# A change to a kernel

A Trainium2 kernel in raw Bass. Each change is traced through the code before it is run; then its result is given, and at the end why.

## The inputs

From the reference program:

~~~python
D_MODEL = 1024
BATCH = 1
SEQ = 256
DEPTH = 2
HEAD_DIM = 64
N_MIX_HEADS = D_MODEL // HEAD_DIM
CONV_WIDTH = D_MODEL // 4
CONV_GROUPS = CONV_WIDTH // HEAD_DIM
RET_HEADS = (N_MIX_HEADS - CONV_GROUPS) // 2
MOBA_HEADS = N_MIX_HEADS - CONV_GROUPS - RET_HEADS
RET_WIDTH = RET_HEADS * HEAD_DIM
MOBA_WIDTH = MOBA_HEADS * HEAD_DIM
IN_COLS = 4 * RET_WIDTH + 3 * MOBA_WIDTH + 3 * CONV_WIDTH
CONV_K = 3
RET_CHUNK = 128
MOBA_BLOCK = 256
MOBA_TOPK = 3
MOBA_Q_CHUNK = 16
REL_BUCKETS = 32
REL_MAX_DIST = 128
ROPE_BASE = 10000.0
D_FF = 256 * ((8 * D_MODEL // 3 + 255) // 256)
DN_ALPHA = (2.0 * DEPTH) ** 0.25
DN_BETA = (8.0 * DEPTH) ** -0.25
LN_EPS = 1e-5
F32 = jnp.float32
CTX_LEN = 256
GRID_W = 64
N_Q_HEADS = 8
N_KV_HEADS = 2
GQA_GROUP = N_Q_HEADS // N_KV_HEADS
Q_WIDTH = N_Q_HEADS * HEAD_DIM
KV_WIDTH = N_KV_HEADS * HEAD_DIM
CONV_WIDTH_2 = D_MODEL - Q_WIDTH
CONV_KERNEL = 31
IN_COLS_2 = Q_WIDTH + 2 * KV_WIDTH + 2 * CONV_WIDTH_2
Q_BLOCK = 128
def setup_inputs(seed=0):
    out = dict(first_inputs(seed))
    for name, value in second_inputs(seed + 1).items():
        if name != "x":
            out[name + "_2"] = value
    return out
def setup_inputs(seed=0):
    import zlib
    import numpy as np
    out = dict(_drawn_inputs(seed))
    spreads = {}
    factors = {'rel_bias': 3.522,
     'q_gain_2': 8.0,
     'k_gain_2': 8.0,
     'conv_b_2': 3.861,
     'ln_g_2': 4.602,
     'ln_b_2': 5.14,
     'beta_attn_2': 5.265,
     'beta_conv_2': 5.383,
     'final_g_2': 2.825}
    for name, (base, spread) in spreads.items():
        noise = np.random.default_rng([zlib.crc32(name.encode()), seed]).standard_normal(out[name].shape)
        drawn = base * np.exp(spread * noise) if base else spread * noise
        out[name] = __import__('jax').numpy.asarray(drawn.astype(out[name].dtype))
    for name, factor in factors.items():
        out[name] = (out[name] * factor).astype(out[name].dtype)
    return out
~~~

## The kernel

This version passes the check below. Parts that the changes do not touch are left out, as marked.

~~~python
from contextlib import ExitStack
import concourse.bass as bass
import numpy as np
from concourse import mybir
F32 = mybir.dt.float32
I32 = mybir.dt.int32
U32 = mybir.dt.uint32
ALU = mybir.AluOpType
ACT = mybir.ActivationFunctionType
AX = mybir.AxisListType.X
P = 128
D = 1024
# ... lines 13 to 17 left out
RET_H, MOBA_H = 6, 6
# ... lines 19 to 21 left out
FT = FF // P
# ... lines 23 to 32 left out
EH, EK, TOPK = 8, 128, 16
PICKS = EH * TOPK
N_EXP = EK * EK
LOW = -3.0e38
RING = 8
# ... lines 38 to 72 left out
class Count:
    def __init__(self):
        self.n, self.reg, self.per = 0, 0, 0
# ... lines 76 to 78 left out
    def value(self):
        return self.n if self.per == 0 else self.n + self.reg * self.per
    def enter(self, reg, per):
        self.reg, self.per, self.start = reg, per, self.n
    def leave(self, rounds):
        assert self.n - self.start == self.per, (self.n - self.start, self.per)
        self.n = self.start + self.per * rounds
        self.per = 0
def program(nc, A, out):
    with ExitStack() as ctx:
# ... lines 89 to 97 left out
        row_landed = [sem(f"row_landed{i}") for i in range(RING)]
# ... lines 99 to 134 left out
        catT_ready = sem("catT_ready")
# ... lines 136 to 143 left out
        conv_done = sem("conv_done")
# ... lines 145 to 150 left out
        dots_ready = sem("dots_ready")
        gelu_ready = sem("gelu_ready")
# ... lines 153 to 156 left out
        rel_dram = nc.dram_tensor("rel_dram", (MOBA_H, 2 * S - 1), F32, kind="Internal")
        bias_dram = nc.dram_tensor("bias_dram", (P, MOBA_H * 3 * P), F32, kind="Internal").ap()
# ... lines 159 to 171 left out
        ROWS = sbuf("ROWS", [P, RING, D])
        H = sbuf("H", [P, TT, D])
        ACC = sbuf("ACC", [P, TT, D])
        PROD = sbuf("PROD", [P, D])
        IDX = sbuf("IDX", [P, TT, PICKS], I32)
        IDXS = sbuf("IDXS", [P, 2, RING2], I32)
        WGT = sbuf("WGT", [P, TT, PICKS])
        DOT = sbuf("DOT", [P, TT, PICKS])
# ... lines 180 to 184 left out
        COEF = sbuf("COEF", [P, TT, PICKS])
# ... lines 186 to 223 left out
        BESIDE = (lambda k: ROWS[:, k, :], row_landed, RING)
        ALONE = (lambda k: W[:, k // 4, (k % 4) * D:(k % 4 + 1) * D], row_landed2, RING2)
        def gather_rows(pool, ring, table, src, n0, n=PICKS):
            slot, landed, size = ring
            with pool.Fori(0, n // (2 * size)) as e:
                for half in range(2):
                    pool.wait_ge(rows_used, e * 2 * size + n0 + half * size + 1)
                    nc.gpsimd.tensor_copy(IDXS[:, half, 0:size], src(e * 2 + half)).then_inc(idx_copied, 1)
                    for k in range(size):
                        pool.wait_ge(rows_used, e * 2 * size + n0 + half * size + k + 1)
                        pool.sem_inc(gather_issued, 1)
                        if k == 0:
                            pool.wait_ge(idx_copied, e * 2 + n0 // size + half + 1)
                            pool.sem_inc(gather_issued, 1)
                        nc.gpsimd.indirect_dma_start(
                            slot(k), None, tables[table], bass.IndirectOffsetOnAxis(IDXS[:, half, k:k + 1], 0),
                        ).then_inc(landed[k], 16)
        def dot_step(dve, ring, h, k, n, before):
            slot, landed, size = ring
            dve.wait_ge(landed[k], (n + before) * 16 + 16)
            nc.vector.tensor_tensor_reduce(slot(k), slot(k), h, 1.0, 0.0, ALU.mult, ALU.add,
                                           DOTS[:, k:k + 1]).then_inc(rows_used, 1)
        def dots_out(dve, ring, dots, n, link):
            size = ring[2]
            dve.wait_ge(rows_used, n * size + 2 * size)
            link(nc.vector.tensor_copy(dots, DOTS[:, 0:size]))
        def dot_round(dve, ring, h, dots, n, before, link):
            for k in range(ring[2]):
                dot_step(dve, ring, h, k, n, before)
            dots_out(dve, ring, dots, n, link)
        def sum_round(dve, ring, acc, coef, n, before):
            slot, landed, size = ring
            for k in range(size):
                dve.wait_ge(landed[k], (n + before) * 16 + 16)
                dve.wait_ge(rows_used, n * size + size + k)
                nc.vector.scalar_tensor_tensor(acc, slot(k), coef(k), acc, ALU.mult, ALU.add).then_inc(rows_used, 1)
# ... lines 260 to 296 left out
        with ExitStack() as ph:
            SCR = sbuf("SCR", [16, P], at=ph)
            SCS = sbuf("SCS", [16, P], at=ph)
            REL = sbuf("REL", [REL_BUCKETS + 1, MOBA_H], at=ph)
            BUCK = sbuf("BUCK", [REL_BUCKETS + 1, 2 * S - 1], at=ph)
            RELT = sbuf("RELT", [MOBA_H, 2 * S - 1], at=ph)
            HANK = sbuf("HANK", [P, MOBA_H, 3 * P], at=ph)
            BIAS = sbuf("BIASS", [P, MOBA_H, 3 * P], at=ph)
            with nc.Block() as block:
                groups = Groups()
                @block.tensor
                def _(pe):
# ... lines 309 to 317 left out
                    nc.tensor.matmul(PS[0:MOBA_H, b, 0:2 * S - 1], REL[:], BUCK[:], start=True,
# ... lines 319 to 322 left out
                    for h in range(MOBA_H):
# ... lines 324 to 338 left out
                def _(act):
# ... lines 340 to 342 left out
                    nc.scalar.copy(RELT[:], PS[0:MOBA_H, 1, 0:2 * S - 1]).then_inc(act_step, 1)
# ... lines 344 to 346 left out
                    for h in range(MOBA_H):
                        for first, n, o in ((P, P, 0), (0, 2 * P, P)):
                            src = bass.AP(rel_dram, h * (2 * S - 1) + first, [[1, P], [1, n]])
                            act.dma_start(HANK[:, h, o:o + n], src).then_inc(late_rows_loaded, 16)
                    mod_act(act, groups, 0)
                    for h in range(MOBA_H):
                        act.wait_ge(groups_done, groups.of("bias", h))
                        nc.scalar.copy(BIAS[:, h, :], PS[:, groups.at["bias", h, "bank"], 0:3 * P]).then_inc(score_read, 1)
                    act.wait_ge(score_read, MOBA_H)
# ... lines 356 to 371 left out
        def stream_buffers(ph, latent):
# ... lines 373 to 375 left out
            B["T1"] = PROD[:, 0:TT * 320].rearrange("p (t n) -> p t n", t=TT)
# ... lines 377 to 404 left out
            B["J"] = sbuf("J", [P, 2, PICKS], U32, at=ph)
            B["JF"] = sbuf("JF", [P, 2, PICKS], at=ph)
            B["EI"] = sbuf("EI", [P, 2 + TT, PICKS], at=ph)
# ... lines 408 to 414 left out
        def stream_pe(pe, groups, B, latent):
# ... lines 416 to 500 left out
            transposes(pe, banks, groups, "yT", lambda t, k: B["Y"][:, t, k * P:(k + 1) * P], 4, catT_ready, 0)
            pe.wait_ge(catT_ready, 2)
            for half in range(2):
# ... lines 504 to 514 left out
                if half == 0:
                    pe.wait_ge(merged_ready, 2)
                    transposes(pe, banks, groups, "oT", lambda t, k: B["O"][:, t, k * P:(k + 1) * P], 4, catT_ready, 2)
                    pe.wait_ge(catT_ready, 4)
# ... lines 519 to 583 left out
        def stream_act(act, groups, B, l, latent):
# ... lines 585 to 644 left out
            for name, k0, beta in (("yT", 4, TAPS2 + 2), ("oT", 0, TAPS2 + 1)):
                for j in range(2):
# ... lines 647 to 650 left out
                    ins.then_inc(catT_ready, 1)
# ... lines 652 to 679 left out
        def stream_dve(dve, link, groups, B, SRC, l, latent):
# ... lines 681 to 691 left out
            def sum_squares(src, width, n=TT):
                i = cur["stat"] % 2
                for t in range(n):
                    ins = nc.vector.tensor_tensor_reduce(PROD[:, 0:width], src(t), src(t), 1.0, 0.0, ALU.mult,
# ... lines 696 to 748 left out
            if latent:
                for h in range(KVH):
                    nc.vector.tensor_copy(B["KT"][:, h, 0:S], KTC[:].rearrange("p l h s -> p (l h) s")[:, bass.ds(l * KVH + h, 1), :].rearrange("p o s -> p (o s)"))
                link(nc.vector.tensor_copy(B["V"][:, 0:TT, :], VC[:].rearrange("p l t n -> p l (t n)")[:, bass.ds(l, 1), :].rearrange("p o n -> p (o n)").rearrange("p (t n) -> p t n", t=TT)))
            dve.sem_inc(rot_ready, 1)
# ... lines 754 to 915 left out
        with ExitStack() as ph:
            PROJ = sbuf("PROJ1", [P, TT, QKV1], at=ph)
            DEC = sbuf("DEC", [P, RET_H, 3 * P], at=ph)
            BIAS = sbuf("BIAS", [P, MOBA_H, 3 * P], at=ph)
            PP = sbuf("PP", [P, 4 * 3 * P], at=ph)
            CF = sbuf("CF", [P, 6 * S], at=ph)
# ... lines 922 to 925 left out
            NM = sbuf("NM1", [P, 2 * MOBA_H], at=ph)
            SUM = sbuf("SUM1", [P, 2, 2 * MOBA_H], at=ph)
# ... lines 928 to 941 left out
            APAD = CF[:, 0:4 * (S + 2)].rearrange("p (i j s) -> p i j s", i=2, j=2)
            HC = PP[:, 0:1024].rearrange("p (i j s) -> p i j s", i=2, j=2)
            HG = [PP[:, 1024:1536].rearrange("p (j s) -> p j s", j=2), PROJ[:, 0, 2048:2560].rearrange("p (j s) -> p j s", j=2)]
            PAIRS = FT // 2
# ... lines 946 to 949 left out
            V_ROUNDS = PICKS // RING
            with nc.Fori(0, L) as l:
                with nc.Block() as block:
                    groups = Groups()
                    taken = {}
                    @block.tensor
                    def _(pe):
# ... lines 957 to 985 left out
                        for h in range(RET_H + 1):
                            if h < RET_H:
# ... lines 988 to 1003 left out
                        for i in range(MOBA_H + 2):
                            if i < MOBA_H:
# ... lines 1006 to 1011 left out
                            if 1 <= i <= MOBA_H:
# ... lines 1013 to 1030 left out
                        transposes(pe, banks, groups, "yT", lambda t, k: YR[:, t, k * P:(k + 1) * P], 3, catT_ready, 0)
                        pe.wait_ge(merged_ready, 2)
                        transposes(pe, banks, groups, "oT", lambda t, k: YM[:, t, k * P:(k + 1) * P], 3, catT_ready, 2)
                        pe.wait_ge(catT_ready, 4)
# ... lines 1035 to 1076 left out
                        with pe.Fori(0, (PAIRS - 3) // 2) as it:
                            for i in (2, 3):
                                up(i, i % 2, it * 2)
                                down(i - 1, (i - 1) % 2, it * 2)
                        taken["per"] = groups.n - at_loop
                        groups.n += taken["per"] * ((PAIRS - 3) // 2 - 1)
                        up(PAIRS - 1, 0, 0)
                        down(PAIRS - 2, 1, 0)
                        down(PAIRS - 1, 0, 0, last=True)
                    @block.sync
                    def _(sp):
# ... lines 1088 to 1094 left out
                            load(c)
                        sp.dma_start(DEC[:].rearrange("p h n -> p (h n)"), A["decay"]).then_inc(consts_loaded, 16)
                        sp.dma_start(BIAS[:].rearrange("p h n -> p (h n)"), bias_dram).then_inc(consts_loaded, 16)
                        for c in range(4, 10):
                            sp.wait_ge(groups_done, groups.of(*last[c - 4]))
                            load(c)
                        up_v = A["w_up"].rearrange("l (k p) (h f n) -> l f h p k n", p=P, h=2, n=2 * P)[l]
                        down_v = A["w_down"].rearrange("l (f j p) n -> l f p j n", p=P, j=2)[l]
                        def load_up(i, r):
                            for half in range(2):
                                sp.dma_start(wslot(r, DK, 512)[:, :, half * 2 * P:(half + 1) * 2 * P], up_v[i, half]
                                             ).then_inc(up_loaded[r], 16)
                        def load_down(i, r):
                            sp.dma_start(wslot(2 + r, 2, D), down_v[i]).then_inc(down_loaded[r], 16)
                        sp.wait_ge(groups_done, groups.of("u", 3))
                        load_down(0, 0)
                        sp.wait_ge(groups_done, groups.of("u", 5))
                        load_down(1, 1)
                        sp.wait_ge(groups_done, groups.of("ms", MOBA_H - 1))
                        for i, name in enumerate(("ln1_g", "ln1_b")):
                            sp.dma_start(PROJ[:, i, 0:D], A[name].rearrange("(o l) n -> l o n", o=1)[l].to_broadcast([P, D])
                                         ).then_inc(late_rows_loaded, 16)
                        sp.wait_ge(groups_done, groups.of("mix", 0, 1))
                        load_up(0, 0)
                        sp.wait_ge(groups_done, groups.of("mix", 1, 1))
                        load_up(1, 1)
                        for i, name in enumerate(("ln2_g", "ln2_b")):
                            sp.dma_start(PROJ[:, i, D:2 * D], A[name].rearrange("(o l) n -> l o n", o=1)[l].to_broadcast([P, D])
                                         ).then_inc(rows_loaded, 16)
                        per = taken["per"]
                        sp.wait_ge(groups_done, groups.of("up", 0, 1))
                        load_up(2, 0)
                        sp.wait_ge(groups_done, groups.of("down", 0))
                        load_down(2, 0)
                        with sp.Fori(0, (PAIRS - 3) // 2) as it:
                            sp.wait_ge(groups_done, it * per + groups.of("up", 1, 1))
                            load_up(it * 2 + 3, 1)
                            sp.wait_ge(groups_done, it * per + groups.of("down", 1))
                            load_down(it * 2 + 3, 1)
                            sp.wait_ge(groups_done, it * per + groups.of("up", 2, 1))
                            load_up(it * 2 + 4, 0)
                            sp.wait_ge(groups_done, it * per + groups.of("down", 2))
                            load_down(it * 2 + 4, 0)
                        sp.wait_ge(rows_used, RING + 2 * PICKS)
                        sp.dma_start(cs_dram[l], PROD[:]).then_inc(stored, 16)
                        sp.wait_ge(stored, 16)
                    @block.scalar
                    def _(act):
                        def bank(*name):
                            act.wait_ge(groups_done, groups.of(*name))
                            return groups.at[name + ("bank",)]
                        for j in range(DK // 2):
                            b = bank("xT", j)
                            nc.scalar.copy(XT[:, 2 * j:2 * j + 2, :].rearrange("p k s -> p (k s)"), PS[:, b, :]).then_inc(xT_ready, 1)
                        for c, (o, n) in enumerate(PROJ_CH):
                            for t in range(TT):
                                b = bank("proj", c, t)
                                nc.scalar.copy(PROJ[:, t, o:o + n], PS[:, b, 0:n]).then_inc(proj_ready, 1)
                        for j in range(6):
                            b = bank("u", j)
                            nc.scalar.copy(CONV[:, j, :], PS[:, b, 0:S]).then_inc(conv_in_ready, 1)
                        act.wait_ge(proj_ready, TT * NPC)
                        nc.scalar.activation(PROJ[:, :, RG:RG + RW], PROJ[:, :, RG:RG + RW], ACT.Silu).then_inc(silu_ready, 1)
                        act.wait_ge(rot_ready, 1)
                        for j in range(3):
                            b = bank("mqk", j)
                            nc.scalar.copy(MT(2 * j), PS[:, b, 0:S])
                            nc.scalar.copy(MT(2 * j + 1), PS[:, b, S:2 * S]).then_inc(qkT_ready, 1)
                        for j in range(3):
                            b = bank("rqk", j)
                            nc.scalar.copy(RT[:, 2 * j:2 * j + 2, :].rearrange("p k s -> p (k s)"), PS[:, b, :]).then_inc(qkT_ready, 1)
                        root(act, TT * RET_H, 0, 1.0 / HD, 0)
                        for i in range(MOBA_H):
                            act.wait_ge(max_ready, i + 1)
                            nc.scalar.activation(PR[:, i % 2, 0:P], PR[:, i % 2, 0:P], ACT.Exp, bias=NM[:, 2 * i:2 * i + 1],
                                                 accum_out=SUM[:, 0, i:i + 1])
                            nc.scalar.activation(PR[:, i % 2, P:3 * P], PR[:, i % 2, P:3 * P], ACT.Exp, bias=NM[:, 2 * i + 1:2 * i + 2],
                                                 accum_out=SUM[:, 0, MOBA_H + i:MOBA_H + i + 1]).then_inc(probs_ready, 1)
                        for name, k0 in (("yT", 0), ("oT", 3)):
                            for j in range(2):
# ... lines 1175 to 1186 stand in the diff
                            if i >= 2:
                                act.wait_ge(conv_done, i + lap)
                            nc.scalar.copy(APAD[:, r, :, 2:2 + S], PS[:, 2 * r, :].rearrange("p (j s) -> p j s", j=2)).then_inc(up_read, 1)
                            act.wait_ge(conv_done, i + 2 + lap)
                            nc.scalar.activation(HC[:, r], HC[:, r], ACT.Gelu).then_inc(gelu_done, 1)
                        act.wait_ge(conv_done, 1)
                        hidden(0, 0, 0, 0)
                        hidden(1, 1, 0, 0)
                        with act.Fori(0, (PAIRS - 3) // 2) as it:
                            hidden(2, 0, it * 2, it * per)
                            hidden(3, 1, it * 2, it * per)
                        hidden(PAIRS - 1, 0, 0, 0)
                        root(act, TT, 2, 1.0, 0)
                    @block.vector
                    def _(dve):
                        link = dve_chain(dve)
                        dve.sem_inc(rows_used, RING)
                        link(nc.vector.tensor_copy(PROD[:], H[:].rearrange("p t d -> p (t d)")[:, bass.ts(l, D)]))
                        link(nc.vector.tensor_copy(COEF[:, 1, :], WGT[:].rearrange("p t d -> p (t d)")[:, bass.ts(l, PICKS)]))
                        nc.vector.tensor_scalar(ALPHAI[:], ident, ALPHA, None, ALU.mult)
                        link(nc.vector.memset(GP[:, :, 0:2], 0.0))
# ... lines 1208 to 1214 stand in the diff
                        link.count.leave(EARLY)
                        taken["dots"] = EARLY * RING
                        def dots(n):
                            for _ in range(n):
                                e, k = divmod(taken["dots"], RING)
                                dot_step(dve, BESIDE, PROD[:], k, e, before)
                                if k == RING - 1:
                                    dots_out(dve, BESIDE, DOT[:, 0, e * RING:(e + 1) * RING], e, link)
                                taken["dots"] += 1
                        dve.wait_ge(proj_ready, TT * NPC)
                        cos, sin = (angles(c).to_broadcast([P, TT, 12, 32]) for c in (C_COS1, C_SIN1))
                        qk = PROJ[:, :, 0:2 * RW].rearrange("p t (h d) -> p t h d", h=12)
                        qr = QROT.rearrange("p t (h d) -> p t h d", h=12)
                        for half, (f1, f2, op) in enumerate(((cos, sin, ALU.subtract), (sin, cos, ALU.add))):
                            nc.vector.tensor_tensor(T1, qk[:, :, :, 0:32], f1, ALU.mult)
                            link(nc.vector.tensor_tensor(T2, qk[:, :, :, 32:64], f2, ALU.mult))
                            ins = nc.vector.tensor_tensor(qr[:, :, :, half * 32:half * 32 + 32], T1, T2, op)
                            if half == 0:
                                link(ins)
                        ins.then_inc(rot_ready, 1)
                        dve.wait_ge(conv_in_ready, 6)
                        dve.wait_ge(rot_ready, 1)
                        link(nc.vector.tensor_tensor(GP[:, :, 2:2 + S], CONV[:, 2:4, :], CONV[:, 4:6, :], ALU.mult))
                        for k in range(3):
                            for j in range(2):
                                tap = COLS[:, 3 * FT + 2 * k + j:3 * FT + 2 * k + j + 1]
                                if k == 0:
                                    ins = nc.vector.tensor_scalar(CT[:, 6 + j, :], GP[:, j, 0:S], tap, None, ALU.mult)
                                else:
                                    ins = nc.vector.scalar_tensor_tensor(CT[:, 6 + j, :], GP[:, j, k:k + S], tap, CT[:, 6 + j, :], ALU.mult, ALU.add)
                            link(ins)
                        nc.vector.tensor_tensor(CT[:, 6:8, :], CT[:, 6:8, :], CONV[:, 0:2, :], ALU.mult).then_inc(conv_ready, 1)
                        dve.wait_ge(consts_loaded, 32)
                        for h in range(RET_H):
                            dve.wait_ge(groups_done, groups.of("rs", h))
                            if h >= 2:
# ... lines 1251 to 1257 stand in the diff
                        def spread(ap):
                            return ap.rearrange("p (t h o) -> p t h o", t=TT, o=1).to_broadcast([P, TT, RET_H, HD])
                        raw = PS[:, 4:6, 0:RW].rearrange("p t (h d) -> p t h d", h=RET_H)
                        yr = YR.rearrange("p t (h d) -> p t h d", h=RET_H)
                        link(nc.vector.tensor_reduce(NM[:, 0:12].rearrange("p (t h) -> p t h", t=TT), raw, AX, ALU.add))
                        link(nc.vector.tensor_scalar(NM[:, 0:12], NM[:, 0:12], 1.0 / HD, None, ALU.mult))
                        link(nc.vector.tensor_tensor(yr, raw, spread(NM[:, 0:12]), ALU.subtract))
                        link(nc.vector.tensor_tensor(SQ, YR, YR, ALU.mult))
                        nc.vector.tensor_reduce(st[:, 0, 0:12].rearrange("p (t h) -> p t h", t=TT),
                                                SQ.rearrange("p t (h d) -> p t h d", h=RET_H), AX, ALU.add).then_inc(stat_ready, 1)
                        def scores(i):
                            dve.wait_ge(groups_done, groups.of("ms", i))
                            if i >= 2:
                                dve.wait_ge(groups_done, groups.of("pT", i - 2))
                            ins = nc.vector.scalar_tensor_tensor(PR[:, i % 2, :], PS[:, groups.at["ms", i, "bank"], 0:3 * P], HD ** -0.5,
                                                                 BIAS[:, i, :], ALU.mult, ALU.add)
                            ins.then_inc(act_in_ready, 1)
                            dve.wait_ge(act_in_ready, i + 1)
                            nc.vector.tensor_reduce(NM[:, 2 * i:2 * i + 1], PR[:, i % 2, 0:P], AX, ALU.max, negate=True)
                            nc.vector.tensor_reduce(NM[:, 2 * i + 1:2 * i + 2], PR[:, i % 2, P:3 * P], AX, ALU.max, negate=True
                                                    ).then_inc(max_ready, 1)
                        scores(0)
                        dve.wait_ge(root_ready, 1)
                        link(nc.vector.reciprocal(ri[:, 0, 0:12], rt[:, 0, 0:12]))
                        link(nc.vector.tensor_tensor(yr, yr, spread(ri[:, 0, 0:12]), ALU.mult))
                        dve.wait_ge(silu_ready, 1)
                        nc.vector.tensor_tensor(YR, YR, PROJ[:, :, RG:RG + RW], ALU.mult).then_inc(merged_ready, 1)
                        for i in range(MOBA_H):
                            if i + 1 < MOBA_H:
                                scores(i + 1)
                            dve.wait_ge(groups_done, groups.of("pT", i))
# ... lines 1289 to 1302 stand in the diff
                                cols = slice(c * 512, (c + 1) * 512)
                                nc.vector.scalar_tensor_tensor(X[:, t, cols], X[:, t, cols], ALPHA, PS[:, groups.at["mix", c, t, "bank"], :],
                                                               ALU.mult, ALU.add).then_inc(mix_read, 1)
                        dve.wait_ge(mix_read, 4)
                        def norm(halves, i, rows):
                            for t in range(TT):
                                nc.vector.bn_stats(BN[:, t, 0:6], halves(t, 0))
                                link(nc.vector.bn_stats(BN[:, t, 6:12], halves(t, 1)))
                                link(nc.vector.bn_aggr(BN[:, t, 12:14], BN[:, t, 0:12]))
                            nc.vector.tensor_copy(st[:, i % 2, 0:TT], BN[:, :, 13]).then_inc(stat_ready, 1)
                            dve.wait_ge(root_ready, i + 1)
                            link(nc.vector.reciprocal(ri[:, i % 2, 0:TT], rt[:, i % 2, 0:TT]))
                            for t in range(TT):
                                for n in range(2):
                                    ins = nc.vector.tensor_scalar(X[:, t, n * 512:(n + 1) * 512], halves(t, n), BN[:, t, 12:13],
                                                                  ri[:, i % 2, t:t + 1], ALU.subtract, ALU.mult)
                            link(ins)
                            link(nc.vector.tensor_tensor(X[:], X[:], PROJ[:, 0:1, rows:rows + D].to_broadcast([P, TT, D]), ALU.mult))
# ... lines 1321 to 1332 stand in the diff
                                for j in range(2):
                                    c = k * FT + j
                                    tap = COLS[:, 2 * i + c:2 * i + c + 1] if pair is None else COLS[:, bass.ds(pair * 2 + c, 1)]
                                    if k == 0:
                                        ins = nc.vector.tensor_scalar(HC[:, r, j, :], APAD[:, r, j, 0:S], tap, None, ALU.mult)
                                    else:
                                        ins = nc.vector.scalar_tensor_tensor(HC[:, r, j, :], APAD[:, r, j, k:k + S], tap, HC[:, r, j, :], ALU.mult, ALU.add)
                                if k < 2:
# ... lines 1341 to 1349 stand in the diff
                                down_before = groups.of("down", 0) if i == 2 else groups.of("down", 1)
                                if i == PAIRS - 1:
                                    down_before = groups.of("down", 2) + per * ((PAIRS - 3) // 2 - 1)
# ... lines 1353 to 1366 stand in the diff
                    @block.gpsimd
                    def _(pool):
                        idx = IDX[:].rearrange("p t n -> p (t n)")
                        for i, table in enumerate(("peer_u_2", "peer_v_2")):
                            gather_rows(pool, BESIDE, table, lambda e: idx[:, bass.ds(l * PICKS + e * RING, RING)], i * PICKS)
                phase_end()
        AR = ROWS[:].rearrange("p k d -> p (k d)")
        KX = AR[:, 0:2 * D].rearrange("p (t d) -> p t d", t=TT)
        KS = AR[:, 2 * D:4 * D].rearrange("p (t d) -> p t d", t=TT)
        KGATE = AR[:, 4 * D:5 * D]
        KVS = AR[:, 5 * D:5 * D + TT * 2 * KVW].rearrange("p (t n) -> p t n", t=TT)
        KD = AR[:, 6 * D:6 * D + TT * 2 * KVW].rearrange("p (t h c d) -> p t h c d", t=TT, h=KVH, c=2)
        KW = CT
        def keys_pe(pe, banks, groups, B):
            pe.wait_ge(keys_loaded, 16 * 6)
            b = banks.take(cols_ready, 2)
            nc.tensor.transpose(PS[:, b, 0:16], B["MODR"][:], ident[0:16, 0:16]).then_inc(groups_done, groups.mark("kcols"))
            groups.at["kcols", "bank"] = b
            pe.wait_ge(norm_ready, 2 * TT)
            transposes(pe, banks, groups, "kxT", lambda t, k: KS[:, t, k * P:(k + 1) * P], DK, xT_ready, 8)
            pe.wait_ge(xT_ready, 12)
            for t in range(TT):
                b = banks.take(proj_ready, 4 + t + 1)
                matmul_rows(pe, b, (0, 2 * KVW), lambda k: XT[:, k, t * P:(t + 1) * P], lambda k: KW[:, k, :], DK).then_inc(
                    groups_done, groups.mark("kproj", t))
                groups.at["kproj", t, "bank"] = b
            pe.wait_ge(rot_ready, 2)
            transposes(pe, banks, groups, "kT", lambda t, k: KD[:, t, k].rearrange("p c d -> p (c d)"), KVH, qkT_ready, 3)
        def keys_sp(sp, B):
            sp.wait_ge(picks_ready, 2 * TT)
            for dst, src in ((KX, cx_dram.rearrange("p (t d) -> p t d", t=TT)), (KS, cs_dram.rearrange("t p d -> p t d")),
                             (KGATE, mod_dram[0, 1:2, 5 * D:6 * D].to_broadcast([P, D])),
                             (B["GAIN"][:, 1, :], A["k_gain_2"][1:2, :].to_broadcast([P, HD])),
                             (B["MODR"][:], mod_dram[1, 1:2, 0:2 * D].rearrange("o (k p) -> (o k) p", p=P)),
                             (KW[:], wview("w_in_2", 1)[:, :, QW:QKV2])):
                sp.dma_start(dst, src).then_inc(keys_loaded, 16)
        def keys_act(act, groups, B):
            root(act, TT, 7, 1.0 / D, 1)
            act.wait_ge(cols_ready, 2)
            for j in range(DK // 2):
                act.wait_ge(groups_done, groups.of("kxT", j))
                for k in range(2):
                    ins = nc.scalar.activation(XT[:, 2 * j + k, :], PS[:, groups.at["kxT", j, "bank"], k * S:(k + 1) * S], ACT.Identity,
                                               bias=B["MODC"][:, 2 * j + k:2 * j + k + 1], scale=B["MODC"][:, 8 + 2 * j + k:9 + 2 * j + k])
                ins.then_inc(xT_ready, 1)
            for t in range(TT):
                act.wait_ge(groups_done, groups.of("kproj", t))
                nc.scalar.copy(KVS[:, t, :], PS[:, groups.at["kproj", t, "bank"], 0:2 * KVW]).then_inc(proj_ready, 1)
            root(act, TT * KVH, 8, 1.0 / HD, 1)
            act.wait_ge(groups_done, groups.of("kT", 0))
            nc.scalar.copy(KTC[:, 1], PS[:, groups.at["kT", 0, "bank"], :].rearrange("p (k s) -> p k s", k=KVH)).then_inc(qkT_ready, 1)
        def keys_dve(dve, link, groups, B, statistic, inverse, step):
            k4 = KVS[:, :, 0:KVW].rearrange("p t (h d) -> p t h d", h=KVH)
            if step == 0:
                dve.wait_ge(keys_loaded, 16 * 6)
                link(nc.vector.tensor_tensor(KS, KS, KGATE.rearrange("p (o d) -> p o d", o=1).to_broadcast([P, TT, D]), ALU.mult))
                link(nc.vector.tensor_tensor(KX, KX, KS, ALU.add))
                for t in range(TT):
                    ins = nc.vector.tensor_tensor_reduce(PROD[:], KX[:, t, :], KX[:, t, :], 1.0, 0.0, ALU.mult, ALU.add, st[:, 1, t:t + 1])
                    if t == 0:
                        link(ins)
                statistic(ins)
            elif step == 1:
                r = inverse(7, TT)
                for t in range(TT):
                    nc.vector.tensor_scalar(KS[:, t, :], KX[:, t, :], r[:, t:t + 1], None, ALU.mult).then_inc(norm_ready, 1)
                dve.wait_ge(groups_done, groups.of("kcols"))
                b = groups.at["kcols", "bank"]
                nc.vector.tensor_copy(B["MODC"][:, 0:8], PS[:, b, 0:8])
                nc.vector.tensor_scalar(B["MODC"][:, 8:16], PS[:, b, 8:16], 1.0, None, ALU.add).then_inc(cols_ready, 1)
            elif step == 2:
                dve.wait_ge(proj_ready, 4 + TT)
                nc.vector.tensor_copy(VC[:, 1], KVS[:, :, KVW:2 * KVW])
                sq = PROD[:, 0:TT * KVW].rearrange("p (t h d) -> p t h d", t=TT, h=KVH)
                link(nc.vector.tensor_tensor(sq, k4, k4, ALU.mult))
                statistic(nc.vector.tensor_reduce(st[:, 0, 0:4].rearrange("p (t h) -> p t h", t=TT), sq, AX, ALU.add))
            else:
                r = inverse(8, TT * KVH)
                link(nc.vector.tensor_tensor(k4, k4, r[:, 0:4].rearrange("p (t h o) -> p t h o", t=TT, o=1).to_broadcast([P, TT, KVH, HD]), ALU.mult))
                for c in range(2):
                    ins = nc.vector.tensor_tensor(KD[:, :, :, c, :], k4, B["GAIN"][:, 1:2, :].rearrange("p (t o) d -> p t o d", t=1).to_broadcast([P, TT, KVH, HD]), ALU.mult)
                ins.then_inc(rot_ready, 1)
        with ExitStack() as ph:
            B = stream_buffers(ph, True)
            for l in range(L):
                with nc.Block() as block:
# ... lines 1453 to 1466 left out
                    def _(act):
                        stream_act(act, groups, B, l, True)
                        for t in range(TT):
# ... lines 1470 to 1472 left out
                            act.wait_ge(dots_ready, t + 1)
                            nc.scalar.activation(DOT[:, t, :], DOT[:, t, :], ACT.Gelu).then_inc(gelu_ready, 1)
                    @block.vector
                    def _(dve):
                        link = dve_chain(dve)
                        search_keys, search_pairs, softmax_tail, statistic, inverse = stream_dve(dve, link, groups, B, X, l, True)
                        dve.sem_inc(rows_used, RING2)
                        rounds = PICKS // RING2
                        before = l * 2 * TT * rounds
# ... lines 1482 to 1485 left out
                        def dot_rounds(t, first, n):
                            with dve.Fori(first, first + n) as e:
                                link.count.enter(e - first, 1)
                                dot_round(dve, ALONE, H[:, t, :], DOT[:, t, bass.ts(e, RING2)], e + 2 * t * rounds, before, link)
                            link.count.leave(n)
                        def sum_rounds(t, first, n):
                            with dve.Fori(first, first + n) as e:
                                sum_round(dve, ALONE, ACC[:, t, :], lambda k: COEF[:, t, bass.ds(e * RING2 + k, 1)], e + (2 * t + 1) * rounds, before)
                        def coefficients(t):
                            dve.sem_inc(dots_ready, 1)
                            softmax_tail(t)
                            dve.wait_ge(gelu_ready, t + 1)
                            link(nc.vector.tensor_tensor(COEF[:, t, :], DOT[:, t, :], WGT[:, t, :], ALU.mult))
                        def onto_stream(t):
                            dve.wait_ge(rows_used, RING2 + 2 * (t + 1) * PICKS)
# ... lines 1501 to 1526 left out
                    def _(pool):
                        stream_pool(pool, groups, B)
                        pool.wait_ge(groups_done, groups.of("pq", TT - 1, 1))
                        half = PICKS // 2
                        for t in range(TT):
                            for i in range(2):
                                pool.wait_ge(picks_ready, 2 * t + i + 1)
                                gather_rows(pool, ALONE, "peer_u_2", lambda e: IDX[:, t, bass.ds(e * RING2 + i * half, RING2)],
                                            2 * t * PICKS + i * half, half)
                            gather_rows(pool, ALONE, "peer_v_2", lambda e: IDX[:, t, bass.ds(e * RING2, RING2)], (2 * t + 1) * PICKS)
# ... lines 1537 to 1562 left out
def constants():
# ... lines 1564 to 1588 left out
    decay = np.zeros((P, RET_H, 3 * P), np.float32)
    for h in range(RET_H):
# ... lines 1591 to 1595 left out
    return {"consts": c, "buckets": buckets, "decay": decay.reshape(P, RET_H * 3 * P)}
# ... lines 1597 to 1614 left out
~~~

## The check

Each version is built for the chip and then run in the instruction-level simulator with its race detector on. The run must end, and the outputs must be finite and agree with the reference within bounds. A version can fail by a data race, a semaphore race, a deadlock, NaN or inf, wrong values, a read of memory that it has not written, or a refusal by the build. The simulator fills memory that was never written with NaN and refuses most reads of bytes that still belong to an earlier tile. The race detector takes semaphore waits and drains, with what follows from them, as order. Queue order serves between TensorE's matmuls and transposes, except in the row-tile case below; on another engine it does not order a compute instruction's write after an earlier compute instruction's read, whatever the distance. It also counts as data races, when nothing orders them, two engines on one PSUM bank and 32-partition quadrant, reads included; two matmuls from different row tiles of one tiling mode into one bank and quadrant; and two Pool instructions in which different Q7 cores both read or both write the same 16 partitions, the cores being counted from each operand's start partition. A wait on an engine's compute instruction covers its earlier compute instructions. Most reads of SBUF or PSUM bytes last written under another tensor's name are refused, padding included.

## Change 1, to the kernel above

~~~diff
--- before.py
+++ after.py
@@ -1175,12 +1175,12 @@
                                 b = bank(name, j)
                                 n = 2 - j
                                 nc.scalar.copy(CT[:, k0 + 2 * j:k0 + 2 * j + n, :].rearrange("p k s -> p (k s)"), PS[:, b, 0:n * S]).then_inc(catT_ready, 1)
-                        act.wait_ge(dots_ready, 1)
-                        nc.scalar.activation(DOT[:, 0, :], DOT[:, 0, :], ACT.Gelu).then_inc(gelu_ready, 1)
                         root(act, TT, 1, 1.0, 0)
                         for j in range(DK // 2):
                             b = bank("x1T", j)
                             nc.scalar.copy(XT[:, 2 * j:2 * j + 2, :].rearrange("p k s -> p (k s)"), PS[:, b, :]).then_inc(xT_ready, 1)
+                        act.wait_ge(dots_ready, 1)
+                        nc.scalar.activation(DOT[:, 0, :], DOT[:, 0, :], ACT.Gelu).then_inc(gelu_ready, 1)
                         per = taken["per"]
                         def hidden(i, r, lap, glap):
                             act.wait_ge(groups_done, groups.of("up", i, 0) + glap)
@@ -1208,7 +1208,7 @@
                         dve.wait_ge(groups_done, groups.of("cols"))
                         nc.vector.tensor_copy(COLS[:], PS[:, 0, 0:3 * FT + 6]).then_inc(cols_ready, 1)
                         before = l * 2 * V_ROUNDS
-                        EARLY, MID = 6, 6
+                        EARLY, PER_HEAD, LATE = 4, 4, 3
                         with dve.Fori(0, EARLY) as e:
                             link.count.enter(e, 1)
                             dot_round(dve, BESIDE, PROD[:], DOT[:, 0, bass.ts(e, RING)], e, before, link)
@@ -1251,7 +1251,7 @@
                                 dve.wait_ge(groups_done, groups.of("rpv", h - 2))
                             nc.vector.tensor_tensor(PT[:, h % 2, :], PS[:, groups.at["rs", h, "bank"], 0:3 * P], DEC[:, h, :], ALU.mult
                                                     ).then_inc(ret_ready, 1)
-                            dots(MID * RING // 2 // RET_H)
+                            dots(PER_HEAD)
                         dve.wait_ge(groups_done, groups.of("rpv", RET_H - 1))
                         def heads(ap):
                             return ap.rearrange("p t (h d) -> p (t h) d", h=RET_H)
@@ -1289,14 +1289,13 @@
                             if i >= 2:
                                 dve.wait_ge(groups_done, groups.of("pv", i - 2))
                             nc.vector.tensor_copy(PT[:, i % 2, :], PS[:, groups.at["pT", i, "bank"], 0:3 * P]).then_inc(probsT_ready, 1)
-                            dots(MID * RING // 2 // MOBA_H)
+                            dots(PER_HEAD)
                         link(nc.vector.reciprocal(SUM[:, 1, :], SUM[:, 0, :]))
                         dve.wait_ge(groups_done, groups.of("pv", MOBA_H - 1))
                         nc.vector.tensor_tensor(YM.rearrange("p t (h d) -> p t h d", h=MOBA_H),
                                                 PS[:, 6:8, 0:MW].rearrange("p t (h d) -> p t h d", h=MOBA_H),
                                                 spread(SUM[:, 1, :]), ALU.mult).then_inc(merged_ready, 1)
-                        dots(PICKS - taken["dots"])
-                        dve.sem_inc(dots_ready, 1)
+                        dots(LATE * RING)
                         for c in range(2):
                             for t in range(TT):
                                 dve.wait_ge(groups_done, groups.of("mix", c, t))
@@ -1321,12 +1320,19 @@
                             nc.vector.tensor_tensor(X[:], X[:], PROJ[:, 1:2, rows:rows + D].to_broadcast([P, TT, D]), ALU.add).then_inc(h_ready, 1)
                         dve.wait_ge(late_rows_loaded, 32)
                         norm(lambda t, n: X[:, t, n * 512:(n + 1) * 512], 1, 0)
+                        dve.wait_ge(catT_ready, 4)
+                        nc.vector.memset(APAD[:, :, :, 0:2], 0.0).then_inc(conv_done, 1)
+                        dots(PICKS - taken["dots"])
+                        dve.sem_inc(dots_ready, 1)
                         dve.wait_ge(gelu_ready, 1)
                         link(nc.vector.tensor_tensor(COEF[:, 0, :], DOT[:, 0, :], COEF[:, 1, :], ALU.mult))
                         link(nc.vector.memset(PROD[:], 0.0))
-                        dve.wait_ge(catT_ready, 4)
-                        nc.vector.memset(APAD[:, :, :, 0:2], 0.0).then_inc(conv_done, 1)
                         per = taken["per"]
+                        def sum_rows(m):
+                            sum_round(dve, BESIDE, PROD[:], lambda k: COEF[:, 0, m * RING + k:m * RING + k + 1] if isinstance(m, int)
+                                      else COEF[:, 0, bass.ds(m * RING + k, 1)], m + V_ROUNDS, before)
+                        for m in range(1):
+                            sum_rows(m)
                         def hidden(i, r, pair, lap, glap, rounds, n8):
                             dve.wait_ge(up_read, i + 1 + lap)
                             for k in range(3):
@@ -1341,9 +1347,7 @@
                                     link(ins)
                             ins.then_inc(conv_done, 1)
                             for v in range(rounds):
-                                m = n8 + v
-                                sum_round(dve, BESIDE, PROD[:], lambda k: COEF[:, 0, m * RING + k:m * RING + k + 1] if isinstance(m, int)
-                                          else COEF[:, 0, bass.ds(m * RING + k, 1)], m + V_ROUNDS, before)
+                                sum_rows(n8 + v)
                             dve.wait_ge(gelu_done, i + 1 + lap)
                             dve.wait_ge(groups_done, groups.of("up", i, 1) + glap)
                             if i >= 2:
@@ -1353,14 +1357,14 @@
                                 dve.wait_ge(groups_done, down_before + glap)
                             nc.vector.tensor_tensor(HG[r], HC[:, r], PS[:, 2 * r + 1, :].rearrange("p (j s) -> p j s", j=2), ALU.mult
                                                     ).then_inc(hidden_ready, 1)
-                        hidden(0, 0, None, 0, 0, 1, 0)
-                        hidden(1, 1, None, 0, 0, 1, 1)
+                        hidden(0, 0, None, 0, 0, 1, 1)
+                        hidden(1, 1, None, 0, 0, 1, 2)
                         with dve.Fori(0, (PAIRS - 3) // 2) as it:
                             link.count.enter(it, 4)
-                            hidden(2, 0, it * 2 + 2, it * 2, it * per, 2, it * 3 + 2)
-                            hidden(3, 1, it * 2 + 3, it * 2, it * per, 1, it * 3 + 4)
+                            hidden(2, 0, it * 2 + 2, it * 2, it * per, 2, it * 3 + 3)
+                            hidden(3, 1, it * 2 + 3, it * 2, it * per, 1, it * 3 + 5)
                         link.count.leave((PAIRS - 3) // 2)
-                        hidden(PAIRS - 1, 0, None, 0, 0, 2, 14)
+                        hidden(PAIRS - 1, 0, None, 0, 0, 1, 15)
                         dve.wait_ge(groups_done, groups.of("down", PAIRS - 1))
                         dve.wait_ge(rows_loaded, 32)
                         norm(lambda t, n: PS[:, 4 + 2 * t + n, :], 2, D)
~~~

### Trace

1. The hunks in order.
- ACT: the `dots_ready` wait and Gelu on `DOT[:, 0, :]` move behind `root(act, TT, 1, ...)` and the x1T copies.
- DVE: `EARLY` goes 6 to 4; `PER_HEAD`, `LATE` are new. Touches `DOTS`, `DOT`, `ROWS`, `rows_used`, `row_landed`.
- Retention loop: `dots(PER_HEAD)`.
- Softmax loop: `dots(PER_HEAD)`; after `merged_ready`, `dots(LATE * RING)`, with the `dots_ready` increment removed there.
- After `norm(..., 1, 0)`: APAD memset (`conv_done`), remaining dots, `dots_ready`, then COEF, PROD memset, new `sum_rows`, and round 0.
- `hidden`: the sum call goes through `sum_rows`; the round numbers in the calls shift.

2. Dot counts. PICKS = EH * TOPK = 128, RING = 8. The Fori does 4 rounds, so `taken["dots"] = EARLY * RING` is 32. The old per-head count was 6*8//2//6 = 4, equal to `PER_HEAD`. Retention: 6*4 = 24, reaching 56. Softmax: 24 more, reaching 80. `dots(24)` reaches 104. `dots(PICKS - taken["dots"])` is 24, reaching 128. Rounds are e = 4..6, 7..9, 10..12, 13..15; every group ends with k = 7, so no half round hangs over a boundary. DOT is filled from column 0 to 127.

3. Do the `rows_used` values follow? DVE starts with `dve.sem_inc(rows_used, RING)`, 8. At e = 15 `dots_out` waits for 15*8 + 16 = 136 = 8 + 128, exactly the last dot's increment. At e = 4 it is 48 = 8 + 40, after five rounds. The Fori's `link.count.enter(e, 1)` sees one link per trip, from `dots_out`, and `leave(EARLY)` uses the same 4.

4. Sum rounds. D_FF = 256*((2730+255)//256) = 2816, FT = 22, PAIRS = 11, trips (11-3)//2 = 4. Round 0 runs in front; hidden(0) does 1, hidden(1) does 2. Trip 0: `it * 3 + 3` gives 3, 4, then 5. Trip 1: 6, 7, 8. Trip 3: 12, 13, 14. The last call does 15. Sixteen rounds, each once, ascending. `rows_used` ends at 8 + 128 + 128 = 264, which is what SP's `sp.wait_ge(rows_used, RING + 2 * PICKS)` asks. The first sum waits 16*8 + 8 + 0 = 136, already met; its landed wait is (16 + before)*16 + 16, the first v row in slot k.

5. Is there a new cycle between ACT and DVE? ACT now does the four catT copies, then root 1, which serves norm's `dve.wait_ge(root_ready, i + 1)` with i = 1, then the x1T copies, then waits for `dots_ready`. DVE does norm 1 (needs root 1 and mix), increments `h_ready`, then `catT_ready` 4, memset, dots, `dots_ready`, then waits `gelu_ready`. With DVE's increment now behind norm 1, ACT's Gelu had to move behind root 1, and it did. x1T needs the `h_ready` products from before the dots. The PE lines between are left out; of the printed DVE increments after `h_ready`, x1T copies precede any that hidden needs. The gather's waits are on `rows_used`, on its own `idx_copied`, and on nothing else, so the dots' rows keep arriving.

6. Could PE's `up` matmuls now starve or collide? While DVE runs the last dots, PE may write banks 0 to 3. Dots use SBUF only: slot, PROD, DOTS. ACT's Gelu on DOT uses SBUF only. ACT's x1T reads keep their place before its `up` reads, with the same `xT_ready` increments. DVE's mix reads are finished by `dve.wait_ge(mix_read, 4)`, before norm. No new PSUM pair appears on the printed lines.

7. PROD's lifetime. It holds the copied H row from the start, and dots now run until after norm 1. Does norm write PROD? Its lines write BN, st, ri and X. The mix lines write X. So e = 13..15 still read the row. The memset of PROD follows `dots_out`'s wait for 136, which covers all reads by dot steps, and a linked copy. Then the memset is linked, so round 0's accumulation reads settled zeros. Within the sum, each step waits `n * size + size + k`, one increment per predecessor, ordering the accumulate chain.

8. DOT, DOTS and COEF. Each round's DOTS overwrite comes after the previous `link(nc.vector.tensor_copy(dots, DOTS...))`. The `dots_ready` increment is a DVE sequencer step behind the last link; `dve_chain` is left out, but other printed code depends on its wait as well, for instance the COEF product feeding sums. ACT then rewrites DOT in place, increments `gelu_ready` from the activation itself, and DVE waits for it before `COEF[:, 0, :]`, also linked. The Trainium skill's VectorE page warns that a stale per-partition scalar is read when no semaphore stands between producer and consumer; here the link stands between COEF and the pointer scalars of `sum_round`.

9. APAD memset. It sits in CF, whose other users include CONV or similar (lines left out). `dve.wait_ge(catT_ready, 4)` still stands directly above it. Of the waits on ACT, what was dropped from in front of it is only the earlier `gelu_ready` wait, whose ACT instruction used to follow the catT copies, so it gave coverage of the same ACT prefix. DVE's own earlier reads of CF are covered by the links within norm 1. Could an ACT write meet the memset? ACT's APAD copies come after `act.wait_ge(conv_done, 1)`.

10. Read of the padding. hidden(0) reads `APAD[:, r, j, 0:S]`, including memset columns, on the same engine, where queue order does not suffice. `dve.wait_ge(up_read, 1)` is incremented by an ACT copy issued after ACT's `conv_done` wait, so the memset is complete first. Later `conv_done` values remain 1 plus one per hidden, matching `i + 2 + lap`.

11. HC and HG. With the last hidden's sum at one round, is HC's overwrite still ordered? At i = 2, `HC[:, 0]` is rewritten after hidden(1)'s link, which comes behind HG(0)'s read of HC. ACT's Gelu on HC is covered by the `gelu_done` wait. None of this depends on the sum count. The loop's `link.count.enter(it, 4)` still sees two links per hidden, since `sum_rows` adds none.

12. Operand forms. `sum_rows(m)` with a Python 0 takes the plain slice; within the Fori, `n8 + v` is an expression and takes `bass.ds`, as the replaced text did. Both slices lie within 128 columns: the largest is 15*8 + 7 = 127. `sum_rows` is defined before hidden calls it and captures its own m, so no late binding arises.

13. Gathers across the switch from u to v. The v gathers start when `rows_used` reaches 128 + 1 and onward, i.e. as slots of the last u round are consumed. They overwrite slot k after dot k of e = 15, which incremented 129 + k; the wait is 128 + k + 1. Ordered. Later dots simply delay them.

14. Weighing: no fault was found. The riskiest new access is the late dots' reading of PROD and ROWS after norm 1, with Gelu behind the x1T copies; it is closed by root 1 standing ahead of `act.wait_ge(dots_ready, 1)` and by the `rows_used` count of 136 before the PROD memset. The remaining doubt is in the omitted aliases and PE waits. The forecast is a pass.

Verdict before the run: it passes the check (chance of passing: 90 in 100).

### Result

The version passed the check.

## Why change 1 passed

A near version deadlocked:

~~~text
DeadlockException: Deadlock detected!
simulate(): machine quiescent with 19 timeline(s) still parked — deadlock:
  core 0 I-13687: parked on SemWait { wait: SyncWait { sync_type: semaphore, id: 135, ant_name: Some("groups_done"), wait_mode: sem_ge_imm, wait_value: Some(73), wait_reg: None }, receive_overhead_ns: 0 }
  core 0 I-13767: parked on SemWait { wait: SyncWait { sync_type: semaphore, id: 181, ant_name: Some("rows_used"), wait_mode: sem_ge_reg, wait_value: None, wait_reg: Some("Pool_tmp_4403") }, receive_overhead_ns: 8 }
[cut]
~~~

From that version to this one:

~~~diff
--- before.py
+++ after.py
@@ -1176,10 +1176,10 @@
                                 n = 2 - j
                                 nc.scalar.copy(CT[:, k0 + 2 * j:k0 + 2 * j + n, :].rearrange("p k s -> p (k s)"), PS[:, b, 0:n * S]).then_inc(catT_ready, 1)
-                        act.wait_ge(dots_ready, 1)
-                        nc.scalar.activation(DOT[:, 0, :], DOT[:, 0, :], ACT.Gelu).then_inc(gelu_ready, 1)
                         root(act, TT, 1, 1.0, 0)
                         for j in range(DK // 2):
                             b = bank("x1T", j)
                             nc.scalar.copy(XT[:, 2 * j:2 * j + 2, :].rearrange("p k s -> p (k s)"), PS[:, b, :]).then_inc(xT_ready, 1)
+                        act.wait_ge(dots_ready, 1)
+                        nc.scalar.activation(DOT[:, 0, :], DOT[:, 0, :], ACT.Gelu).then_inc(gelu_ready, 1)
                         per = taken["per"]
                         def hidden(i, r, lap, glap):
@@ -1321,4 +1321,6 @@
                         dve.wait_ge(late_rows_loaded, 32)
                         norm(lambda t, n: X[:, t, n * 512:(n + 1) * 512], 1, 0)
+                        dve.wait_ge(catT_ready, 4)
+                        nc.vector.memset(APAD[:, :, :, 0:2], 0.0).then_inc(conv_done, 1)
                         dots(PICKS - taken["dots"])
                         dve.sem_inc(dots_ready, 1)
@@ -1326,6 +1328,4 @@
                         link(nc.vector.tensor_tensor(COEF[:, 0, :], DOT[:, 0, :], COEF[:, 1, :], ALU.mult))
                         link(nc.vector.memset(PROD[:], 0.0))
-                        dve.wait_ge(catT_ready, 4)
-                        nc.vector.memset(APAD[:, :, :, 0:2], 0.0).then_inc(conv_done, 1)
                         per = taken["per"]
                         def sum_rows(m):
~~~

The easiest place to break is the loop between ScalarE and VectorE around the first norm. VectorE now runs `dots(PICKS - taken["dots"])` and `dve.sem_inc(dots_ready, 1)` behind `norm(..., 1, 0)`, and that norm stops at `dve.wait_ge(root_ready, i + 1)` with i = 1. Only `root(act, TT, 1, 1.0, 0)` supplies that value. In this version it stands ahead of `act.wait_ge(dots_ready, 1)`, so the root, then the norm, then the last dots, then the Gelu can follow one another.

The near version kept `act.wait_ge(dots_ready, 1)` ahead of the root. ScalarE then waits for dots that VectorE issues only after the norm, and VectorE waits for the root behind that wait: a cycle. With 104 dots done, `rows_used` is 8 + 104 = 112, and the gather's next row needs 113. That is likely the Pool wait on `rows_used` in the message (I-13767). The `groups_done` wait for 73 is likely a downstream victim. The two waits that form the cycle are not in the printed part.

The rule comes from the code: an in-order engine cannot reach an increment behind its own unmet wait.

PROD stays safe as well. `dots_out` at round 15 waits for 136 before PROD is cleared.

The trace in hindsight. The forecast was right. Step 5 decided it: it set the moved `dots_ready` increment against `root_ready` and found the Gelu correctly behind root 1, which is exactly what the near version lacks.

Recounted: 32, 56, 80, 104 and 128 dots; sum rounds 0 to 15; `rows_used` 136 and finally 264; 129 + k for the slot reuse.

Steps 8, 9 and 11 lean on `dve_chain`, which is left out, and step 9 guesses at CF's other users ("CONV or similar"). Steps 5 and 6 rest on unseen PE lines. The pass settles these doubts for the simulator and its race detector only; no chip run is shown.

To carry over. When work that raises a semaphore is moved behind a wait on another engine's result, check that the other engine produces that result before it waits on the moved semaphore.
